# A change to a kernel

A Trainium2 kernel in Tile. Each change is traced through the code before it is run; then its result is given, and at the end why.

## The inputs

From the reference program:

~~~python
D_MODEL = 1024
BATCH = 1
SEQ = 2048
DEPTH = 1
DEC_BATCH = 8
DEC_SEQ = 16
PAST_LEN = 2048
CHUNK = 64
Q_BLOCK = 128
N_MEM = 256
H_FOX = 8
DH_FOX = 64
H_RET = 4
DK_RET = 128
DV_RET = 256
H_MEM = 4
DH_MEM = 128
W_FOX = H_FOX * DH_FOX
W_RET_QK = H_RET * DK_RET
W_RET_V = H_RET * DV_RET
W_MEM = H_MEM * DH_MEM
N_BRANCH = 3
D_IN = 4 * W_FOX + H_FOX + 2 * W_RET_QK + 2 * W_RET_V + 2 * W_MEM + N_BRANCH * D_MODEL
FORGET_BIAS = 3.0
ROPE_BASE = 10000.0
EPS = 1e-6
kernel_name = 'hybrid_fox_retention_memory_stream_step'
_drawn_inputs = setup_inputs
def setup_inputs(seed: int = 0) -> dict:
    key = jax.random.key(seed)
    ks = jax.random.split(key, 24)
    f32 = jnp.float32
    def nrm(k, shape, scale):
        return jax.random.normal(k, shape, f32) * scale
    return {
        'x_prompt': nrm(ks[0], (BATCH, SEQ, D_MODEL), 1.0),
        'x_sample': nrm(ks[1], (DEC_BATCH, DEC_SEQ, D_MODEL), 1.0),
        'mem_prompt': nrm(ks[2], (BATCH, N_MEM, D_MODEL), 1.0),
        'cache_fox_k': nrm(ks[3], (DEPTH, DEC_BATCH, PAST_LEN, H_FOX, DH_FOX), 1.0),
        'cache_fox_v': nrm(ks[4], (DEPTH, DEC_BATCH, PAST_LEN, H_FOX, DH_FOX), 1.0),
        'cache_fox_logf': jax.nn.log_sigmoid(FORGET_BIAS + nrm(ks[5], (DEPTH, DEC_BATCH, PAST_LEN, H_FOX), 1.0)),
        'state_ret': nrm(ks[6], (DEPTH, DEC_BATCH, H_RET, DK_RET, DV_RET), 0.5),
        'cache_mem_k': nrm(ks[7], (DEPTH, DEC_BATCH, N_MEM, H_MEM, DH_MEM), 1.0),
        'cache_mem_v': nrm(ks[8], (DEPTH, DEC_BATCH, N_MEM, H_MEM, DH_MEM), 1.0),
        'g_norm': 1.0 + nrm(ks[9], (DEPTH, D_MODEL), 0.02),
        'g_mem_norm': 1.0 + nrm(ks[10], (DEPTH, D_MODEL), 0.02),
        'w_in': nrm(ks[11], (DEPTH, D_MODEL, D_IN), D_MODEL ** -0.5),
        'b_f': FORGET_BIAS + nrm(ks[12], (DEPTH, H_FOX), 0.1),
        'b_merge': nrm(ks[13], (DEPTH, N_BRANCH * D_MODEL), 0.02),
        'g_fox_q': 1.0 + nrm(ks[14], (DEPTH, DH_FOX), 0.02),
        'g_fox_k': 1.0 + nrm(ks[15], (DEPTH, DH_FOX), 0.02),
        'g_mem_q': 1.0 + nrm(ks[16], (DEPTH, DH_MEM), 0.02),
        'g_mem_k': 1.0 + nrm(ks[17], (DEPTH, DH_MEM), 0.02),
        'w_mem_kv': nrm(ks[18], (DEPTH, D_MODEL, 2 * W_MEM), D_MODEL ** -0.5),
        'w_p_fox': nrm(ks[19], (DEPTH, W_FOX, D_MODEL), W_FOX ** -0.5),
        'w_p_ret': nrm(ks[20], (DEPTH, W_RET_V, D_MODEL), W_RET_V ** -0.5),
        'w_p_mem': nrm(ks[21], (DEPTH, W_MEM, D_MODEL), W_MEM ** -0.5),
        'w_out': nrm(ks[22], (DEPTH, D_MODEL, D_MODEL), D_MODEL ** -0.5),
    }
def setup_inputs(seed=0):
    import zlib
    import numpy as np
    out = dict(_drawn_inputs(seed))
    spreads = {}
    factors = {'cache_fox_logf': 17.244,
     'g_mem_norm': 2.919,
     'b_merge': 8.0,
     'g_fox_q': 24.06,
     'g_fox_k': 9.161,
     'g_mem_q': 8.0,
     'g_mem_k': 2.909}
    for name, (base, spread) in spreads.items():
        noise = np.random.default_rng([zlib.crc32(name.encode()), seed]).standard_normal(out[name].shape)
        drawn = base * np.exp(spread * noise) if base else spread * noise
        out[name] = __import__('jax').numpy.asarray(drawn.astype(out[name].dtype))
    for name, factor in factors.items():
        out[name] = (out[name] * factor).astype(out[name].dtype)
    return out
~~~

## The kernel

This version passes the check below. Parts that the changes do not touch are left out, as marked.

~~~python
from contextlib import ExitStack
import numpy as np
import concourse.bass as bass
import concourse.tile as tile
from concourse import mybir
from concourse._compat import with_exitstack
F32 = mybir.dt.float32
F32R = mybir.dt.float32r
BF16 = mybir.dt.bfloat16
I32 = mybir.dt.int32
AF = mybir.ActivationFunctionType
ALU = mybir.AluOpType
# ... lines 13 to 15 left out
P = 128
D = 1024
EPS = 1e-6
SEQ = 2048
NB, TS = 8, 16
# ... lines 21 to 27 left out
SAMPLE = 16
THIRDS = [((0, 1, 2), (3, 4, 5)), ((6, 7, 8), (9, 10, 11)), ((12, 13), (14, 15))]
OUT_W = {2: 256, 3: 512, 4: 512}
# ... lines 31 to 35 left out
def _consts():
# ... lines 37 to 54 left out
    half = 64
# ... lines 56 to 62 left out
def body(ctx: ExitStack, tc: tile.TileContext, a, o, stop=99):
    nc = tc.nc
    V, S, G, T = nc.vector, nc.scalar, nc.gpsimd, nc.tensor
    S.preload_act_table_set("exp_and_others")
    cp = ctx.enter_context(tc.tile_pool(name="const", bufs=1))
    sp = ctx.enter_context(tc.tile_pool(name="small", bufs=3))
    dr = ctx.enter_context(tc.tile_pool(name="dram", bufs=1, space=DRAM))
    ps = {}
    def psum_pools(stack, **bufs):
        ps.clear()
        for n, k in bufs.items():
            ps[n] = stack.enter_context(tc.tile_pool(name="ps_" + n, bufs=k, space=PSUM))
    def psum_more(stack, side, **bufs):
        for n, k in bufs.items():
            ps[n] = stack.enter_context(tc.tile_pool(name="ps_" + n, bufs=k, space=PSUM, side=side))
    banks = []
    def pmm():
        n = banks.pop(0)
        banks.append(n)
        return ps[n].tile([P, 512], F32, name=n)
    def ptp(dt=F32):
        return ps["tp"].tile([P, 512], dt, name="tp")
# ... lines 85 to 90 left out
    def pdt(dt=F32):
        return ps["tp"].tile([P, 512], dt, name="tp")
# ... lines 93 to 110 left out
    def constants():
# ... lines 112 to 116 left out
        nc.sync.dma_start(gq, a["g_fox_q"].partition_broadcast(P))
        V.tensor_scalar(gq, gq, 0.125, None, ALU.mult)
        nc.sync.dma_start(gk, a["g_fox_k"].partition_broadcast(P))
        nc.sync.dma_start(gmq, a["g_mem_q"].partition_broadcast(P))
        nc.sync.dma_start(gmk, a["g_mem_k"].partition_broadcast(P))
        nc.sync.dma_start(bfb, a["b_f"].partition_broadcast(P))
# ... lines 123 to 150 left out
    def f32(t):
        return t.bitcast(F32)
    def dma(out, in_):
        nc.sync.dma_start(out, in_)
    def rsqrt(ms, n, scale):
        v = sp.tile([P, 16], F32, name="rs_v")[:, :n]
        y = sp.tile([P, 16], F32, name="rs_y")[:, :n]
        t = sp.tile([P, 16], F32, name="rs_t")[:, :n]
        V.tensor_scalar(v, ms, scale, EPS, ALU.mult, ALU.add)
        V.tensor_scalar(y.bitcast(I32), v.bitcast(I32), -0.5, 1597463007.0, ALU.mult, ALU.add)
        for _ in range(3):
            V.tensor_tensor(t, y, y, ALU.mult)
            V.scalar_tensor_tensor(t, t, -0.5, v, ALU.mult, ALU.mult)
            V.scalar_tensor_tensor(y, t, 1.5, y, ALU.add, ALU.mult)
        return y
    def split(h, l, src, eng=None):
        if eng is None:
            S.copy(h, src)
        else:
            eng.tensor_copy(h, src)
        V.tensor_tensor(l, src, f32(h), ALU.subtract)
    def wload_plain(wp, src, chunks, cols, eng=None):
        wh = wp.tile([P, 2048], F32R, name="wh")
        wl = wp.tile([P, 2048], F32R, name="wl")
        n = chunks * cols
        whv = wh[:, :n].rearrange("p (c n) -> p c n", n=cols)
        wlv = wl[:, :n].rearrange("p (c n) -> p c n", n=cols)
        sv = src.rearrange("(c p) n -> p c n", p=P)
        hc = chunks // 2
        for i in range(2):
            raw = wp.tile([P, 1024], F32, name="wraw")
            rv = raw[:, :hc * cols].rearrange("p (c n) -> p c n", n=cols)
            dma(rv, sv[:, i * hc:(i + 1) * hc])
            S.copy(whv[:, i * hc:(i + 1) * hc], rv)
            (eng if eng and i else V).tensor_tensor(wlv[:, i * hc:(i + 1) * hc], rv, f32(whv[:, i * hc:(i + 1) * hc]), ALU.subtract)
        return whv, wlv
    def mm3(out, lh, ll, rh, rl, first, last):
        T.matmul(out, lh, rh, start=first, stop=False)
        T.matmul(out, lh, rl, start=False, stop=False)
        T.matmul(out, ll, rh, start=False, stop=last)
    A11, A12, A22, S1, S2, S3, S4 = range(7)
    B11, B21, B22, T1, T2, T3, T4 = range(7)
    BLOCKS = {B11: (0, 0), B21: (1, 0), B22: (1, 1)}
    WR, WO, RAW = 5, 5, 4
    def projection(hp, wp, pw):
        ho = [[hp.tile([P, 4, 384], F32R, name=f"ho{k}{i}") for i in range(2)] for k in range(7)]
        def norm(srcs, gt, start=None):
            n = len(srcs)
            ms = sp.tile([P, 2], F32, name="n_ms")
            xs = [pw.tile([P, D], F32, name="x") for _ in srcs]
            for x, src in zip(xs, srcs):
                dma(x, src)
            if start:
                start()
            for i, x in enumerate(xs):
                z = pw.tile([P, D], BF16, name="hll")
                S.activation(z, x, AF.Square, accum_out=ms[:, i:i + 1])
            r = rsqrt(ms[:, :n], n, 1.0 / D)
            for i, x in enumerate(xs):
                V.scalar_tensor_tensor(x, x, r[:, i:i + 1], gt, ALU.mult, ALU.mult)
            return xs
        def xT(x, half):
            p = ptp()
            for j in range(4):
                c = 4 * half + j
                T.transpose(p[:, j * P:(j + 1) * P], x[:, c * P:(c + 1) * P], ident)
            return p.rearrange("p (c t) -> p c t", t=P)
        def put(k, cs, src, eng=None):
            h, l = ho[k][0][:, :, cs], ho[k][1][:, :, cs]
            S.copy(h, src)
            (eng or V).tensor_tensor(l, src, f32(h), ALU.subtract)
        def a_sums(p11, p21, p12, p22, cs, w):
            def tmp(nm):
                return pw.tile([P, 512], F32, name=nm).rearrange("p (c t) -> p c t", c=4)[:, :, :w]
            a11, a21, s = tmp("hlh"), tmp("hll"), tmp("hlh")
            b = p11()
            S.copy(a11, b)
            put(A11, cs, b)
            b = p21()
            S.copy(a21, b)
            b = p22()
            V.tensor_tensor(s, b, a21, ALU.add)
            put(A22, cs, b)
            G.tensor_tensor(a21, a11, a21, ALU.subtract)
            put(S1, cs, s)
            G.tensor_tensor(s, s, a11, ALU.subtract)
            put(S3, cs, a21, G)
            put(S2, cs, s)
            b = p12()
# ... lines 240 to 250 stand in the diff
                S.copy(v[half], xT(x, half))
            a_sums(lambda: v[0][:, :, :64], lambda: v[0][:, :, 64:], lambda: v[1][:, :, :64], lambda: v[1][:, :, 64:],
# ... lines 253 to 274 stand in the diff
                        t = block(*BLOCKS[k])
                    else:
                        t = raw()
                        dma(t, sums[k])
                    yield put_w(t, V)
                return
            r = {k: block(*BLOCKS[k]) for k in (B11, B21)}
            r12, r22 = block(0, 1), block(1, 1)
            def total(k, out, x, y, op):
                G.tensor_tensor(out, x, y, op)
                if sums:
                    dma(sums[k], out)
                return out
            yield put_w(r[B11], V)
            t3 = total(T3, raw(), r22, r12, ALU.subtract)
            t1 = total(T1, r12, r12, r[B11], ALU.subtract)
            t2 = total(T2, r[B11], r[B11], t3, ALU.add)
            yield put_w(r[B21], V)
            yield put_w(t2, V)
            t4 = total(T4, r[B21], r[B21], t2, ALU.subtract)
            yield put_w(t1, V)
            yield put_w(t3, G)
            yield put_w(r22, V)
            yield put_w(t4, G)
        def bank(n, w):
            return ps[n].tile([P, 512], F32, name=n)[:, :w]
        def prod(out, lh, ll, rh, rl, first, last):
            for c in range(4):
                T.matmul(out, lh(c), rh(c), start=first and c == 0, stop=False, skip_group_check=True)
                T.matmul(out, lh(c), rl(c), start=False, stop=False, skip_group_check=True)
                T.matmul(out, ll(c), rh(c), start=False, stop=last and c == 3, skip_group_check=True)
        def unit(mm, w, sink):
            t = {}
            def keep(nm):
                t[nm] = pw.tile([P, 384], F32, name="kp", bufs=6)[:, :w]
                S.copy(t[nm], t["a"])
            def p0():
                t["a"] = bank("a", w)
                mm(t["a"], A11, 0, True, False)
                keep("c1")
            def p1():
                b = bank("b", w)
                mm(b, A12, 1, True, True)
                sink(0, 0, b, t["c1"])
            def p2():
                mm(t["a"], S2, 2, False, False)
                keep("u2")
            def p3():
                t["c"] = bank("b", w)
                mm(t["c"], S1, 3, True, False)
            def p4():
                mm(t["a"], S3, 4, False, False)
                keep("u3")
                sink(1, 1, t["c"], t["u3"])
            def p5():
                mm(t["c"], S4, 5, False, True)
                sink(0, 1, t["c"], t["u2"])
            def p6():
                mm(t["a"], A22, 6, False, True)
                sink(1, 0, t["a"], None)
            return [p0, p1, p2, p3, p4, p5, p6]
        def natural(i, ops, w, done):
            t = {}
            cs = slice(i * P, (i + 1) * P)
            def mm(out, ka, k, first, last):
                prod(out, lambda c: ho[ka][0][:, c, cs], lambda c: ho[ka][1][:, c, cs],
                     lambda c: ops[k][0][:, c], lambda c: ops[k][1][:, c], first, last)
            def sink(r, n, in0, in1):
                if "raw" not in t:
                    t["raw"] = pw.tile([P, 1040], F32, name="raw", bufs=RAW)[:, :4 * w].rearrange("p (t n) -> p t n", t=2)
                d = t["raw"][:, r, n * w:(n + 1) * w]
                if in1 is None:
                    S.copy(d, in0)
                else:
                    V.tensor_tensor(d, in0, in1, ALU.add)
            return unit(mm, w, sink), lambda: done(t["raw"])
        def natural_sample(ops, w, done):
            t = {}
            cs = slice(256, 384)
            def mm(out, ka, k, first, last):
                prod(out, lambda c: ho[ka][0][:, c, cs], lambda c: ho[ka][1][:, c, cs],
                     lambda c: ops[k][0][:, c], lambda c: ops[k][1][:, c], first, last)
            def p0():
                t["a"] = bank("a", w)
                mm(t["a"], A11, 0, True, False)
                t["c1"] = pw.tile([P, 384], F32, name="kp", bufs=6)[:, :w]
                S.copy(t["c1"], t["a"])
            def p1():
                b = bank("b", w)
                mm(b, A12, 1, True, True)
                t["raw"] = pw.tile([P, 1040], F32, name="raw", bufs=RAW)
                V.tensor_tensor(t["raw"][:, :w], b, t["c1"], ALU.add)
            def p3():
                mm(t["a"], A11, 3, False, False)
            def p5():
                mm(t["a"], A12, 5, False, True)
                S.copy(t["raw"][:, w:2 * w], t["a"])
            return [p0, p1, None, p3, None, p5, None], lambda: done(t["raw"][:, :2 * w].unsqueeze(1))
        def rows(dst, ts, w, c0=0):
            v = dst[:, c0:c0 + w].rearrange("(s p) c -> p s c", p=P)
            return v[:, ts[0]:ts[0] + 1] if len(ts) == 1 else v[:, ts[0]:ts[1] + 1:ts[1] - ts[0]]
        def out_rows(name, ts, w):
            if ts[0] == SAMPLE:
                return o[name + "_s"].unsqueeze(1)
            return rows(o[name + "_p"], ts, w)
        def headnorm(raw, n, nh, dh, gt):
            flat = raw[:, :n * 512]
            sq = pw.tile([P, 1024], F32, name="x")
            S.activation(sq[:, :n * 512], flat, AF.Square)
            k = n * nh
            ms = sp.tile([P, 16], F32, name="hn_ms")[:, :k]
            V.tensor_reduce(ms, sq[:, :n * 512].rearrange("p (k d) -> p k d", d=dh), AX.X, ALU.add)
            r = rsqrt(ms, k, 1.0 / dh)
            r3 = flat.rearrange("p (k d) -> p k d", d=dh)
            G.tensor_tensor(r3, r3, gt.unsqueeze(1).broadcast_to([P, k, dh]), ALU.mult)
            V.tensor_tensor(r3, r3, r.unsqueeze(2).broadcast_to([P, k, dh]), ALU.mult)
        def store_T(raw, n, ts, dH, dL):
            for i in range(n):
# ... lines 393 to 395 left out
                h = pw.tile([P, 512], F32R, name="hlh")
                l = pw.tile([P, 512], F32R, name="hll")
# ... lines 398 to 401 left out
        later = []
        clock = [0]
        def put_off(g):
            later.append((clock[0] + 3, g))
        def n512(raw, n):
            return raw.rearrange("p t n -> p (t n)")
        def do_qk(which, gt, dH, dL):
            def f(raw, n, ts):
                headnorm(n512(raw, n), n, 8, 64, gt)
# ... lines 411 to 417 left out
        def do_v(raw, n, ts):
            dma(out_rows("fv", ts, 512), raw[:, :, :512])
            for i in range(n):
                vt = pw.tile([P, 1024], F32R, name="x").rearrange("p (h d) -> p h d", h=8)
                r3 = raw[:, i, :512].rearrange("p (h d) -> p h d", d=64)
                S.copy(vt[:, :, :64], r3)
                V.tensor_tensor(vt[:, :, 64:], r3, f32(vt)[:, :, :64], ALU.subtract)
                dma(f32(vhl)[ts[i] * P:(ts[i] + 1) * P], f32(vt))
                V.tensor_tensor(zf[:, ts[i]], raw[:, i, 512:520], bfb, ALU.add)
        def do_rope(which, dst):
            def f(raw, n, ts):
                flat = n512(raw, n)
                if which == "k":
                    so = K_KS + (4 if ts[0] == SAMPLE else 0)
                    x4 = flat.rearrange("p (t h d) -> p t h d", t=n, h=4)
                    G.tensor_tensor(x4, x4, kc[:, so:so + 4].unsqueeze(1).unsqueeze(3).broadcast_to([P, n, 4, P]), ALU.mult)
                rt = pw.tile([P, 2, 192], F32, name="hll")[:, :n]
                dma(rt, rows(a["rope"], ts, 192))
                rb = pw.tile([P, 1024], F32, name="x")[:, :n * 512]
                b5 = rb.rearrange("p (s h k d) -> p s h k d", s=n, k=2, d=64)
                x5 = flat.rearrange("p (s h k d) -> p s h k d", s=n, k=2, d=64)
                for k in range(2):
                    G.tensor_tensor(b5[:, :, :, k], x5[:, :, :, 1 - k],
# ... lines 441 to 443 left out
                V.tensor_tensor(flat, flat, rb, ALU.add)
                dma(rows(dst, ts, 512), raw)
            return f
        def do_rv(gi):
            def f(raw, n, ts):
                dma(rows(rvd, ts, 512, gi * 512), raw)
            return f
        def do_rg(gi):
            def f(raw, n, ts):
                flat = n512(raw, n)
                t = pw.tile([P, 1024], F32, name="x")[:, :n * 512]
                S.activation(t, flat, AF.Tanh, scale=0.5)
                V.scalar_tensor_tensor(flat, t, 1.0, flat, ALU.add, ALU.mult)
                dma(rows(rgd, ts, 512, gi * 512), raw)
            return f
        def tgroup(ops, third, evac):
            N = 320 if len(third[0]) == 2 else 384
            units = []
            for f in range(2):
                fs = slice(f * P, (f + 1) * P)
                def mm(out, ka, k, first, last, fs=fs):
                    prod(out, lambda c: ops[k][0][:, c, fs], lambda c: ops[k][1][:, c, fs],
                         lambda c: ho[ka][0][:, c, :N], lambda c: ho[ka][1][:, c, :N], first, last)
                units.append((unit(mm, N, lambda t, n, in0, in1, f=f: evac(in0, in1, n * 256 + f * P, third, t)), None))
            return units
        def store_f(dst, r0, third, t, tile_):
            m = len(third[t]) * P
            c = third[t][0] * P
            dma(dst[r0:r0 + P, c:c + m], tile_[:, :m])
# ... lines 473 to 486 stand in the diff
                store_f(dst, r0, third, t, th)
            return ev
# ... lines 489 to 495 stand in the diff
                else:
                    V.tensor_tensor(z, in0, in1, ALU.add)
                    S.activation(z, z, AF.Tanh, scale=0.5, bias=bm[:, fc:fc + 1])
                store_f(gtd, gi * 512 + r0, third, t, z)
            return ev
        gn = pw.tile([P, D], F32, name="gn", bufs=1)
        def do_mk(raw, n, ts):
            headnorm(n512(raw, n), n, 4, 128, gmk)
            dma(rows(o["mk_p"], ts, 512), raw)
            put_off(lambda: store_T(raw, n, ts, mkH, mkL))
        def do_mv(raw, n, ts):
            dma(rows(o["mv_p"], ts, 512), raw)
            dma(rows(mvd, ts, 512), raw)
        win = a["w_in"]
        nat = {
            "fk": (C_FK, do_qk("k", gk, ktH, ktL)), "fq": (C_FQ, do_qk("q", gq, qtH, qtL)), "fv": (C_FV, do_v),
            "rk": (C_RK, do_rope("k", rkd)), "rq": (C_RQ, do_rope("q", rqd)),
            "rv0": (C_RV, do_rv(0)), "rv1": (C_RV + 512, do_rv(1)), "rg0": (C_RG, do_rg(0)), "rg1": (C_RG + 512, do_rg(1)),
            "mq": (C_MQ, do_mq),
        }
        fm = {"fg": (C_FG, silu_evac(fgd)), "mg": (C_MG, silu_evac(mgd))}
        for g6 in range(6):
            fm[f"gl{g6}"] = (C_GL + g6 * 512, gate_evac(g6))
        order = ["rv0", "fk", "gl0", "fq", "gl1", "fv", "gl2", "rk", "gl3", "rq", "gl4", "mq", "gl5", "mg", "fg", "rg0", "rg1", "rv1"]
# ... lines 520 to 548 stand in the diff
                    u = [natural(i, ops, w, fn_of(fn, 2, ts)) for i, ts in enumerate(tp)]
# ... lines 550 to 596 stand in the diff
    psum_pools(stage, a=3, b=3, tp=2)
    with tc.tile_pool(name="hp", bufs=1) as hp, tc.tile_pool(name="w", bufs=2) as wp, tc.tile_pool(name="pw", bufs=2) as pw:
        projection(hp, wp, pw)
    stage.close()
    def forget(fp):
        w = NSLOT * 8
        zz = zf.rearrange("p s h -> p (s h)")
        def st(nm):
            return fp.tile([P, NSLOT * 8], F32, name=nm)
        e, u, wv, w2, q = st("ls_e"), st("ls_u"), st("ls_w"), st("ls_w2"), st("ls_q")
        V.scalar_tensor_tensor(u, zz, -1.0, zz, ALU.mult, ALU.max)
        S.activation(e, u, AF.Exp, scale=-1.0)
        V.tensor_scalar(u, e, 2.0, None, ALU.add)
        V.reciprocal(u, u)
# ... lines 611 to 613 left out
        for j in range(7, 0, -1):
            V.scalar_tensor_tensor(q, q, 1.0 / (2 * j + 1), w2, ALU.add, ALU.mult)
        V.scalar_tensor_tensor(q, q, 1.0, wv, ALU.add, ALU.mult)
        lf = fp.tile([P, NSLOT, 8], F32, name="lf")
        V.tensor_scalar(u, zz, 0.0, None, ALU.min)
        V.scalar_tensor_tensor(lf.rearrange("p s h -> p (s h)"), q, -2.0, u, ALU.mult, ALU.add)
        dma(o["logf_p"].rearrange("(s p) h -> p s h", p=P), lf[:, :16])
        V.tensor_copy(lfs, lf[:, SAMPLE])
        dma(o["logf_s"], lfs)
        dma(lfd, lfs)
        def row(nm, dt=F32):
            return fp.tile([8, SEQ], dt, name=nm)
        yield
        one = row("ra", F32R)
        G.memset(f32(one), 1.0)
# ... lines 629 to 632 left out
        for i in range(16):
# ... lines 634 to 636 left out
            if i % 4 == 3:
                S.copy(lr[:, (i // 4) * 512:(i // 4 + 1) * 512], p[:8, :])
        yield
        V.tensor_tensor_scan(cr, lr, lr, 0.0, ALU.add, ALU.bypass)
        ch = row("ra", F32R)
        S.copy(ch, cr)
        V.tensor_tensor(cl, cr, f32(ch), ALU.subtract)
        dma(f32(crq)[:, 0], f32(ch))
        dma(f32(crq)[:, 1], f32(cl))
        for r, t, nm in ((2, ch, "rb"), (3, cl, "rc")):
            ng = row(nm, F32R)
# ... lines 648 to 650 left out
    def wave(units, skew=1):
        live, units, step = [], list(units), 0
        while live or units:
            if units and step % skew == 0:
                live.append(units.pop(0))
            step += 1
            for u in list(live):
                try:
                    next(u)
                except StopIteration:
                    live.remove(u)
            yield
    def paced(g, n, total):
        for _ in g:
            yield total / n
    def weave(*streams):
        live = [[g, 0.0, n] for g, n in streams]
        while live:
            s = min(live, key=lambda v: v[1] / v[2])
            try:
                s[1] += next(s[0]) or 1
            except StopIteration:
# ... lines 673 to 685 left out
    def ret_parts(rw, q, k, v):
# ... lines 687 to 690 left out
        for src, dst in ((q, qt), (k, kt)):
            p = ptp()
            for h in range(4):
                T.transpose(p[:, h * P:(h + 1) * P], src[:, h * P:(h + 1) * P], ident)
            S.copy(dst, p)
        S.copy(qh, qt)
        G.tensor_tensor(ql, qt, f32(qh), ALU.subtract)
        knh = rw.tile([P, 512], F32R, name="knh")
        knl = rw.tile([P, 512], F32R, name="knl")
        S.copy(knh, k)
        G.tensor_tensor(knl, k, f32(knh), ALU.subtract)
        vh = rw.tile([P, 1024], F32R, name="vh")
        vl = rw.tile([P, 1024], F32R, name="vl")
        S.copy(vh, v)
        G.tensor_tensor(vl, v, f32(vh), ALU.subtract)
        return qt, kt, qh, ql, knh, knl, vh, vl
    def ret_scores(rw, qt, kt, mask, nm="sm"):
        sc = prm()
        for h in range(4):
            c = slice(h * P, (h + 1) * P)
            T.matmul(sc[:, c], kt[:, c], qt[:, c], start=True, stop=True)
        sm = rw.tile([P, 512], F32, name=nm, bufs=1)
        V.tensor_tensor(sm, sc, mask, ALU.mult)
        smh = rw.tile([P, 512], F32R, name="smh")
        sml = rw.tile([P, 512], F32R, name="sml")
        S.copy(smh, sm)
# ... lines 717 to 732 stand in the diff
            hc = slice(h * 256, (h + 1) * 256)
            G.tensor_scalar(g[:, hc], g[:, hc], sa[:, h:h + 1], 0.5, ALU.mult, ALU.mult)
            V.scalar_tensor_tensor(y[:, hc], ob[:, h], mv[:, h, 0:1], g[:, hc], ALU.subtract, ALU.mult)
        return y
    def ret_store(rw, y, t):
        for k2 in range(2):
            p = ptp()
            for j in range(4):
                c = 4 * k2 + j
                T.transpose(p[:, j * P:(j + 1) * P], y[:, c * P:(c + 1) * P], ident)
            yt = rw.tile([P, 4, P], F32, name="yt")
            S.copy(yt, p.rearrange("p (c t) -> p c t", t=P))
            dma(ind[512 + k2 * 512:512 + (k2 + 1) * 512, t * P:(t + 1) * P].rearrange("(c p) t -> p c t", p=P), yt)
    def retention(rp, rw):
        cur = [None, None, None]
        mask = rp.tile([P, 512], F32, name="rmask")
        def unit(t):
# ... lines 750 to 758 left out
            for h2 in range(2):
# ... lines 760 to 767 left out
                S.copy(ob[:, 2 * h2:2 * h2 + 2], op.rearrange("p (h v) -> p h v", h=2))
            sn = rw.tile([P, 4, 256], F32, name="st")
            for h2 in range(2):
# ... lines 771 to 777 left out
                if t:
                    for i in range(2):
                        h = 2 * h2 + i
                        V.scalar_tensor_tensor(sn[:, h], so[:, h], GAMMA[h] ** P, u[:, i], ALU.mult, ALU.add)
                else:
                    S.copy(sn[:, hs], u)
# ... lines 784 to 794 left out
        def sample():
            q, k, v, g = ret_load(rw, SAMPLE)
# ... lines 797 to 803 left out
            for z in zs:
                G.memset(f32(z), 0.0)
            yield
            ob = rw.tile([P, 4, 256], F32, name="ob")
            for h2 in range(2):
# ... lines 809 to 815 left out
                if h2:
                    for z in zs:
                        for b in (NB - 2, NB - 1):
                            G.memset(f32(z)[:, b % 2, :, b * TS:(b + 1) * TS], 0.0)
                for b in range(NB):
                    bs = slice(b * TS, (b + 1) * TS)
# ... lines 822 to 826 left out
                    G.tensor_tensor(s0, s0, gpb[:, hs], ALU.mult)
                    zb = [z[:, b % 2] for z in zs]
                    for z, src in zip(zb, (qh, ql)):
                        if b >= 2:
                            V.memset(f32(z)[:, :, (b - 2) * TS:(b - 1) * TS], 0.0)
                        V.tensor_copy(z[:, :, bs], f32(src).rearrange("p (h l) -> p h l", h=4)[:, hs, bs])
                    zk = rw.tile([P, 2, 256], F32R, name="kt")
                    for z, src in ((zk[:, 0], knh), (zk[:, 1], knl)):
                        V.tensor_scalar(z, f32(src)[:, h2 * 256:(h2 + 1) * 256], kc[:, K_BM + b:K_BM + b + 1], None, ALU.mult)
# ... lines 836 to 844 left out
                    V.tensor_tensor(sn, up.rearrange("p (h v) -> p h v", h=2), s0, ALU.add)
                    dma(o["ret_state_s"][b][hs].rearrange("h k v -> k h v"), sn)
                    yield
                S.copy(ob[:, hs], op.rearrange("p (h v) -> p h v", h=2))
            y = ret_norm(rw, ob, g, kc[:, K_DQ + 4:K_DQ + 8])
            yield
            ret_store(rw, y, SAMPLE)
        yield from wave([unit(t) for t in range(16)] + [sample()])
    def chunks(n):
        out, k = [], 0
        while n - k > 0:
            r = n - k
            w = min(r, 512)
            out.append((k, w))
            k += w
        return out
    def softmax_scale(nmx, l, f, nq, ncx, name):
# ... lines 862 to 864 left out
        nm = sp.tile([P, 2], F32, name=name + "nm")[:, :nq]
        V.tensor_reduce(nm, nmx, AX.X, ALU.min)
        V.tensor_tensor(f, nm.unsqueeze(2).broadcast_to([P, nq, ncx]), nmx, ALU.subtract)
        S.activation(f, f, AF.Exp)
        V.tensor_tensor(l, l, f, ALU.mult)
        V.tensor_reduce(nm, l, AX.X, ALU.add)
        V.reciprocal(nm, nm)
        V.tensor_tensor(f, f, nm.unsqueeze(2).broadcast_to([P, nq, ncx]), ALU.mult)
# ... lines 873 to 884 left out
    def load_k(pool, h, c):
        r = slice(h * 64, (h + 1) * 64)
        cs = slice(c * 512, (c + 1) * 512)
        ka = pool.tile([P, 512], F32R, name="ka")
        kb = pool.tile([68, 512], F32R, name="kb")
        vv = pool.tile([P, 4, P], F32R, name="vv")
        dma(f32(ka)[0:64], f32(ktH)[r, cs])
        dma(f32(ka)[64:128], f32(ktH)[r, cs])
        dma(f32(kb)[0:64], f32(ktL)[r, cs])
# ... lines 894 to 896 left out
    def fox(f0, fp, fw):
        kvs = {}
        nk, nq = [1], [0]
        def scores(h, b, st):
# ... lines 901 to 919 left out
            for ci in range(ncx):
                for j in range(2):
# ... lines 922 to 924 left out
                    last = ci == ncx - 1
                    ka, kb, _ = kv[ci]
# ... lines 927 to 940 left out
        def values(h, b, st):
# ... lines 942 to 948 left out
            def prep(k2):
                p = ptp()
                pv = p.rearrange("p (k t) -> p k t", k=2)
                ph = fw.tile([P, 2, 256], F32R, name="ph", bufs=5)
                pl = fw.tile([P, 2, 256], F32R, name="pl", bufs=5)
                for kk in range(2):
                    for j in range(2):
                        if k2 == b and kk == 1 and j == 0:
                            continue
                        T.transpose(pv[:, kk, j * P:(j + 1) * P], pts[j][2 * k2 + kk], ident)
                if k2 == b:
                    split(ph[:, 0], pl[:, 0], pv[:, 0])
                    split(ph[:, 1, P:], pl[:, 1, P:], pv[:, 1, P:])
                else:
                    split(ph, pl, pv)
                return ph, pl
# ... lines 965 to 978 left out
            bs = slice(base, base + 64)
# ... lines 980 to 996 left out
    def decode_fox(dp, dw):
# ... lines 998 to 1012 left out
        tp = dp.tile([P, P], F32, name="sufm")
# ... lines 1014 to 1042 left out
        for i in range(2):
            pair = [dp.tile([P, 4, 160], F32R, name=f"qb{i}{k}") for k in range(2)]
# ... lines 1045 to 1047 left out
        def unit(b):
# ... lines 1049 to 1054 left out
            cs = dw.tile([P, 16, 8], F32, name="cs")
# ... lines 1056 to 1072 left out
            for ci in range(5):
# ... lines 1074 to 1090 left out
                else:
                    w = 16
                    bs = slice(b * TS, (b + 1) * TS)
# ... lines 1094 to 1145 left out
            for g4 in range(4):
                c0 = 96 * g4 - 32 * (g4 % 2)
                T.matmul(p[:, c0:c0 + 64], os[:, g4 * P:(g4 + 1) * P], sumid, start=True, stop=True)
            pv = p[:, :384].rearrange("p (g c) -> p g c", g=4)
            bs = slice(b * TS, (b + 1) * TS)
# ... lines 1151 to 1153 left out
        yield from wave([unit(b) for b in range(NB)], 5)
        dma(ind[0:512, sl0].rearrange("(g p) t -> p g t", p=P), oT)
    def mem_prompt(dp, dw):
# ... lines 1157 to 1203 left out
        yield from wave([unit(b, h) for b in range(8) for h in range(4)])
    def decode_mem(dp, dw):
# ... lines 1206 to 1217 left out
        def unit(b):
            bs = slice(b * TS, (b + 1) * TS)
# ... lines 1220 to 1277 left out
        yield from wave([unit(b) for b in range(NB)])
# ... lines 1279 to 1286 left out
        for _ in g:
            pass
    def pools(stack, side, *names):
        return [stack.enter_context(tc.tile_pool(name=n, bufs=k, side=side)) for n, k in names]
    def out_block(b, n, wp, ip, op, ow, weng):
# ... lines 1292 to 1301 left out
        for dc in range(8):
            wH, wL = wload_plain(wp, a["w_p"][dc], 16, P, weng)
            gt = ow.tile([P, 3, OUT_W[n]], F32, name="gt")
# ... lines 1305 to 1318 left out
        for gi in range(4):
            wH, wL = wload_plain(wp, a["w_out"][:, gi * 256:(gi + 1) * 256], 8, 256, weng)
            cc = slice(gi * 256, (gi + 1) * 256)
            for i in range(n):
                t = b + i
                if t == SAMPLE:
                    xs, ys = a["x_sample"][:, cc], o["y_s"][:, cc]
                else:
                    xs, ys = a["x_prompt"][t * P:(t + 1) * P, cc], o["y_p"][t * P:(t + 1) * P, cc]
# ... lines 1328 to 1335 left out
    with ExitStack() as st3:
        wout = []
        def lane_left():
# ... lines 1339 to 1354 left out
            with ExitStack() as st:
                po, pw = pools(st, "left", ("op", 1), ("ow", 2))
# ... lines 1357 to 1370 left out
        psum_pools(st3, tp=3)
        run(weave((lane_right(), 1), (lane_left(), 1)))
        ip, = pools(st3, "right", ("oi", 1))
        po, pw = pools(st3, "left", ("op", 1), ("ow", 2))
# ... lines 1375 to 1414 left out
~~~

## The check

Each version is built for the chip and then run in the instruction-level simulator with its race detector on. The run must end, and the outputs must be finite and agree with the reference within bounds. A version can fail by a data race, a semaphore race, a deadlock, NaN or inf, wrong values, a read of memory that it has not written, or a refusal by the build. The simulator fills memory that was never written with NaN and refuses most reads of bytes that still belong to an earlier tile. Tile gives a tile its slot at its first write; tiles of one tag take their slots in the order in which the code first writes them, while other ready work may be reordered; a deadlock over slots is found when the kernel is built.

## Change 1, to the kernel above

~~~diff
--- before.py
+++ after.py
@@ -240,11 +240,46 @@
             put(A12, cs, b)
             V.tensor_tensor(s, b, s, ALU.subtract)
             put(S4, cs, s, G)
+        def scaled(tag, srcs, r, j, gt):
+            xs = [pw.tile([P, D], F32, name=tag) for _ in srcs]
+            for i, (x, src) in enumerate(zip(xs, srcs)):
+                dma(x, src)
+                V.scalar_tensor_tensor(x, x, r[:, j + i:j + i + 1], gt, ALU.mult, ALU.mult)
+            return xs
+        def a_parts(x1, x2, cs):
+            def tmp(nm):
+                return pw.tile([P, 512], F32, name=nm).rearrange("p (c t) -> p c t", c=4)
+            b = xT(x1, 0)
+            a11 = tmp("hlh")
+            S.copy(a11, b)
+            put(A11, cs, b)
+            yield
+            put(A12, cs, xT(x1, 1))
+            yield
+            b = xT(x2, 0)
+            a21 = tmp("hll")
+            S.copy(a21, b)
+            b = xT(x2, 1)
+            s1 = tmp("hlh")
+            V.tensor_tensor(s1, b, a21, ALU.add)
+            s2 = tmp("hll")
+            G.tensor_tensor(s2, s1, a11, ALU.subtract)
+            put(S2, cs, s2)
+            yield
+            put(S1, cs, s1)
+            G.tensor_tensor(a21, a11, a21, ALU.subtract)
+            yield
+            put(S3, cs, a21)
+            yield
+            V.tensor_tensor(s1, xT(x1, 1), s2, ALU.subtract)
+            put(S4, cs, s1)
+            yield
+            put(A22, cs, xT(x2, 1))
+            yield
         def norm_pair(src1, src2, gt, i, start=None):
             x1, x2 = norm([src1, src2], gt, start)
             a_sums(lambda: xT(x1, 0), lambda: xT(x2, 0), lambda: xT(x1, 1), lambda: xT(x2, 1), slice(i * P, (i + 1) * P), P)
-        def norm_sample(gt):
-            x, = norm([a["x_sample"]], gt)
+        def sample_parts(x):
             xs = pw.tile([P, 1024], F32, name="x").rearrange("p (k c t) -> p k c t", k=2, c=4)
             v = [xs[:, 0], xs[:, 1]]
             for half in range(2):
@@ -253,22 +288,56 @@
                    slice(256, 320), 64)
             put(A11, slice(320, 384), v[0][:, :, 64:])
             put(A12, slice(320, 384), v[1][:, :, 64:])
+        M21 = S1
+        def mem_parts(x1, x2):
+            cs = slice(0, P)
+            put(A11, cs, xT(x1, 0))
+            yield
+            put(A12, cs, xT(x1, 1))
+            yield
+            yield
+            put(M21, cs, xT(x2, 0))
+            yield
+            yield
+            yield
+            put(A22, cs, xT(x2, 1))
+            yield
+        def mem_product(src, c0, done):
+            d = pw.tile([P, 1040], F32, name="raw", bufs=RAW)[:, :1024].rearrange("p (t n) -> p t n", t=2)
+            cs = slice(0, P)
+            for nh in range(2):
+                banks_ = [bank("a", 256), bank("b", 256)]
+                for dh in range(2):
+                    w = plain(src, c0, dh, nh)
+                    for r, ka in enumerate(((A11, A12), (M21, A22))):
+                        k = ka[dh]
+                        prod(banks_[r], lambda c: ho[k][0][:, c, cs], lambda c: ho[k][1][:, c, cs],
+                             lambda c: w[0][:, c], lambda c: w[1][:, c], dh == 0, dh == 1)
+                S.copy(d[:, 0, nh * 256:(nh + 1) * 256], banks_[0])
+                V.tensor_copy(d[:, 1, nh * 256:(nh + 1) * 256], banks_[1])
+            done(d)
+        def wraw(w):
+            return wp.tile([P, 4, 260], F32, name="wr", bufs=WR)[:, :, :w]
+        def wblock(src, c0, w, dh, nh):
+            t = wraw(w)
+            dma(t, src[dh * 512:(dh + 1) * 512, c0 + nh * w:c0 + (nh + 1) * w].rearrange("(c p) n -> p c n", p=P))
+            return t
+        def wsplit(t, w, eng):
+            h = wp.tile([P, 4, 260], F32R, name="wh", bufs=WO)[:, :, :w]
+            l = wp.tile([P, 4, 260], F32R, name="wl", bufs=WO)[:, :, :w]
+            if eng is G:
+                G.tensor_scalar(h, t, 1.0, 1.0, ALU.mult, ALU.mult)
+            else:
+                S.copy(h, t)
+            eng.tensor_tensor(l, t, f32(h), ALU.subtract)
+            return h, l
         def operands(src, c0, w, sums, first):
             def raw():
-                return wp.tile([P, 4, 260], F32, name="wr", bufs=WR)[:, :, :w]
+                return wraw(w)
             def block(dh, nh):
-                t = raw()
-                dma(t, src[dh * 512:(dh + 1) * 512, c0 + nh * w:c0 + (nh + 1) * w].rearrange("(c p) n -> p c n", p=P))
-                return t
+                return wblock(src, c0, w, dh, nh)
             def put_w(t, eng):
-                h = wp.tile([P, 4, 260], F32R, name="wh", bufs=WO)[:, :, :w]
-                l = wp.tile([P, 4, 260], F32R, name="wl", bufs=WO)[:, :, :w]
-                if eng is G:
-                    G.tensor_scalar(h, t, 1.0, 1.0, ALU.mult, ALU.mult)
-                else:
-                    S.copy(h, t)
-                eng.tensor_tensor(l, t, f32(h), ALU.subtract)
-                return h, l
+                return wsplit(t, w, eng)
             if not first:
                 for k in (B11, B21, T2, T1, T3, B22, T4):
                     if k in BLOCKS:
@@ -473,14 +542,18 @@
             if len(third[0]) == 2:
                 c = SAMPLE * P + 64 * t
                 dma(dst[r0:r0 + P, c:c + 64], tile_[:, m:m + 64])
+        half = []
+        def gz(w):
+            if not half:
+                t = pw.tile([P, D], F32, name="gz")
+                half.extend((t[:, 512:], t[:, :512]))
+            return half.pop()[:, :w]
         def silu_evac(dst):
             def ev(in0, in1, r0, third, t):
                 w = in0.shape[-1]
-                z = pw.tile([P, 384], F32, name="gz", bufs=4)[:, :w]
-                th = pw.tile([P, 384], F32, name="gz", bufs=4)[:, :w]
-                if in1 is None:
-                    z = in0
-                else:
+                th = gz(w)
+                z = in0 if in1 is None else gz(w)
+                if in1 is not None:
                     V.tensor_tensor(z, in0, in1, ALU.add)
                 S.activation(th, z, AF.Tanh, scale=0.5)
                 V.scalar_tensor_tensor(th, th, 1.0, z, ALU.add, ALU.mult)
@@ -489,7 +562,7 @@
         def gate_evac(gi):
             def ev(in0, in1, r0, third, t):
                 w = in0.shape[-1]
-                z = pw.tile([P, 384], F32, name="gz", bufs=4)[:, :w]
+                z = gz(w)
                 fc = 4 * gi + r0 // P
                 if in1 is None:
                     S.activation(z, in0, AF.Tanh, scale=0.5, bias=bm[:, fc:fc + 1])
@@ -520,29 +593,38 @@
         def start():
             dma(ident, a["consts"][:, :P])
             dma(gn, a["g_norm"].partition_broadcast(P))
+        def tokens(t):
+            return a["x_sample"] if t == SAMPLE else a["x_prompt"][t * P:(t + 1) * P]
         def prep(i, pair):
-            norm_pair(*[a["x_prompt"][t * P:(t + 1) * P] for t in pair], gn, i, start if 0 in pair else None)
-        def prep_mem():
-            gm = pw.tile([P, D], F32, name="gn", bufs=1)
-            dma(gm, a["g_mem_norm"].partition_broadcast(P))
-            norm_pair(a["mem_prompt"][:P], a["mem_prompt"][P:], gm, 0)
+            norm_pair(*[tokens(t) for t in pair], gn, i, start if 0 in pair else None)
         def fn_of(fn, n, ts):
             return lambda raw: fn(raw, n, ts)
+        nexts = []
+        for third in THIRDS[1:]:
+            nexts.append([tokens(t) for pair in zip(*third) for t in pair] + ([tokens(SAMPLE)] if len(third[0]) == 2 else []))
+        nexts.append([a["mem_prompt"][:P], a["mem_prompt"][P:]])
+        roots = [pw.tile([P, 8], F32, name="nx_r", bufs=1), pw.tile([P, 8], F32, name="nx_s", bufs=1)]
+        msq = pw.tile([P, 8], F32, name="nx_ms", bufs=1)
+        def stats(ti, gi):
+            srcs = nexts[ti]
+            if 1 <= gi <= len(srcs):
+                x = pw.tile([P, D], F32, name="x")
+                dma(x, srcs[gi - 1])
+                z = pw.tile([P, D], BF16, name="hll")
+                S.activation(z, x, AF.Square, accum_out=msq[:, gi - 1:gi])
+            elif gi == len(srcs) + 2:
+                n = len(srcs)
+                V.tensor_copy(roots[ti % 2][:, :n], rsqrt(msq[:, :n], n, 1.0 / D))
         groups = []
         kept = {g: {k: dr.tile([P, 4, 260 if g == "fv" else 256], F32, name=f"sum_{g}{k}") for k in (T1, T2, T3, T4)} for g in order}
-        for third in THIRDS:
+        for ti, third in enumerate(THIRDS):
             tp = list(zip(*third))
             for gi, g in enumerate(order):
                 w = 260 if g == "fv" else 256
                 sums = kept[g]
-                preps = {}
-                if gi == 0:
-                    preps = {i: (lambda i=i, pair=pair: prep(i, pair)) for i, pair in enumerate(tp)}
-                    if len(third[0]) == 2:
-                        preps[2] = lambda: norm_sample(gn)
                 if g in fm:
                     c0, ev = fm[g]
-                    groups.append((win, c0, w, sums, third[0][0] == 0, lambda ops, third=third, ev=ev: tgroup(ops, third, ev), preps))
+                    groups.append((win, c0, w, sums, ti == 0, lambda ops, third=third, ev=ev: tgroup(ops, third, ev), ti, gi))
                     continue
                 c0, fn = nat[g]
                 def make(ops, tp=tp, fn=fn, w=w, third=third):
@@ -550,47 +632,116 @@
                     if len(third[0]) == 2:
                         u.append(natural_sample(ops, w, fn_of(fn, 1, (SAMPLE,))))
                     return u
-                groups.append((win, c0, w, sums, third[0][0] == 0, make, preps))
-        for gi, fn in enumerate((do_mk, do_mv)):
-            groups.append((a["w_mem_kv"], gi * 512, 256, None, True, lambda ops, fn=fn: [natural(0, ops, 256, fn_of(fn, 2, (0, 1)))],
-                           {} if gi else {0: prep_mem}))
+                groups.append((win, c0, w, sums, ti == 0, make, ti, gi))
         ready = []
+        mem = [(gi, nh, dh) for gi in range(2) for nh in range(2) for dh in range(2)]
         def supply():
-            for src, c0, w, sums, first, _, _ in groups:
+            for src, c0, w, sums, first, *_ in groups:
                 for p in operands(src, c0, w, sums, first):
                     ready.append(p)
                     yield
+            for gi, nh, dh in mem:
+                ready.append(wsplit(wblock(a["w_mem_kv"], gi * 512, 256, dh, nh), 256, V))
+                yield
         feed = supply()
-        used = 0
-        for n, (*_, make, preps) in enumerate(groups):
+        used = [0]
+        def take():
+            while len(ready) < used[0] + WO:
+                if next(feed, StopIteration) is StopIteration:
+                    break
+            used[0] += 1
+            return ready[used[0] - 1]
+        def plain(src, c0, dh, nh):
+            return take()
+        def tick():
+            clock[0] += 1
+            if later and later[0][0] <= clock[0]:
+                later.pop(0)[1]()
+        last = len(order) - 1
+        lag = (0, 1, 3)
+        gm = None
+        first_parts = None
+        for make, ti, gi in [g[5:] for g in groups]:
             ops = [None] * 7
             units = make(ops)
             nu = len(units)
-            if preps:
+            todo = {}
+            if gi == 0 and ti == 0:
                 steps = [(d - i, i) for d in range(7 + nu - 1) for i in range(nu) if 0 <= d - i < 7]
+                for i, pair in enumerate(zip(*THIRDS[0])):
+                    todo.setdefault(steps.index((0, i)), []).append(lambda i=i, pair=pair: prep(i, pair))
+            elif gi == 0:
+                steps = [(d - lag[i], i) for d in range(7 + lag[nu - 1]) for i in reversed(range(nu)) if 0 <= d - lag[i] < 7]
+                third, r = THIRDS[ti], roots[(ti - 1) % 2]
+                pairs = list(zip(*third))
+                def at(i, ahead, k, fn):
+                    todo.setdefault(max(0, steps.index((k, i)) - ahead), []).append(fn)
+                for k in range(2, 7):
+                    at(1, 3, k, lambda g=second: next(g))
+                if nu == 3 and len(pairs) == 3:
+                    third_ = {}
+                    def begin(pairs=pairs, r=r):
+                        third_["g"] = a_parts(*scaled("x", [tokens(t) for t in pairs[2]], r, 4, gn), slice(256, 384))
+                    todo.setdefault(0, []).append(begin)
+                    for k in range(7):
+                        at(2, 4, k, lambda: next(third_["g"]))
+                else:
+                    def begin(r=r):
+                        third_x.extend(scaled("x", [tokens(SAMPLE)], r, 4, gn))
+                    third_x = []
+                    todo.setdefault(0, []).append(begin)
+                    at(2, 3, 0, lambda: sample_parts(third_x[0]))
             else:
                 steps = [(k, i) for k in range(7) for i in range(nu)]
-            for k, i in steps:
-                if k == 0 and i in preps:
-                    preps[i]()
-                    if n == 0 and i == 0:
+            if gi == last:
+                r = roots[ti % 2]
+                if ti < 2:
+                    pairs = list(zip(*THIRDS[ti + 1]))
+                    src = [[tokens(t) for t in p] for p in pairs]
+                    nx = {}
+                    def begin(src=src, r=r):
+                        nx[0] = a_parts(*scaled("x", src[0], r, 0, gn), slice(0, P))
+                        nx[1] = scaled("gz", src[1], r, 2, gn)
+                    def begin1():
+                        nx[2] = a_parts(*nx[1], slice(P, 2 * P))
+                        next(nx[2])
+                    todo.setdefault(0, []).append(begin)
+                    for k in range(7):
+                        todo.setdefault(steps.index((k, 0)) + 1, []).append(lambda: next(nx[0]))
+                    todo.setdefault(steps.index((6, 1)) + 1, []).append(begin1)
+                else:
+                    nx = {}
+                    def begin(r=r):
+                        gm = pw.tile([P, D], F32, name="gn", bufs=1)
+                        dma(gm, a["g_mem_norm"].partition_broadcast(P))
+                        nx[0] = mem_parts(*scaled("x", nexts[2], r, 0, gm))
+                    todo.setdefault(0, []).append(begin)
+                    for k in range(7):
+                        todo.setdefault(steps.index((k, 0)) + 1, []).append(lambda: next(nx[0]))
+            seen = 0
+            for n, (k, i) in enumerate(steps):
+                for fn in todo.get(n, ()):
+                    fn()
+                    if gi == 0 and ti == 0 and n == 0:
                         next(feed)
                         constants()
                 if ops[k] is None:
-                    while len(ready) < used + WO:
-                        if next(feed, StopIteration) is StopIteration:
-                            break
-                    ops[k] = ready[used]
-                    used += 1
+                    ops[k] = take()
+                if n == 1:
+                    stats(ti, gi)
                 run_ = units[i][0][k]
                 if run_:
                     run_()
                 if i == nu - 1:
-                    clock[0] += 1
-                    if later and later[0][0] <= clock[0]:
-                        later.pop(0)[1]()
+                    tick()
                 if k == 6 and units[i][1]:
                     units[i][1]()
+            if gi == last and ti < 2:
+                next(nx[2])
+                second = nx[2]
+        for gi, fn in enumerate((do_mk, do_mv)):
+            mem_product(a["w_mem_kv"], gi * 512, fn_of(fn, 2, (0, 1)))
+            tick()
         while later:
             later.pop(0)[1]()
     stage = ExitStack()
@@ -717,16 +868,16 @@
         G.tensor_tensor(sml, sm, f32(smh), ALU.subtract)
         return smh, sml
     def ret_norm(rw, ob, g, dq, nm="y"):
-        bs = sp.tile([P, 4, 6], F32, name="bs")
-        mv = sp.tile([P, 4, 2], F32, name="mv")
+        bs = rw.tile([P, 4, 6], F32, name="bs")
+        mv = rw.tile([P, 4, 2], F32, name="mv")
         for h in range(4):
             V.bn_stats(bs[:, h], ob[:, h])
             V.bn_aggr(mv[:, h], bs[:, h])
-        v2 = sp.tile([P, 4], F32, name="gv")
+        v2 = rw.tile([P, 4], F32, name="gv")
         V.tensor_tensor(v2, mv[:, :, 1], dq, ALU.mult)
         V.tensor_tensor(v2, v2, dq, ALU.mult)
         r = rsqrt(v2, 4, 1.0)
-        sa = sp.tile([P, 4], F32, name="gsa")
+        sa = rw.tile([P, 4], F32, name="gsa")
         V.tensor_tensor(sa, r, dq, ALU.mult)
         y = rw.tile([P, 1024], F32, name=nm)
         for h in range(4):
~~~

### Trace

1. Hunks in order.
 - Hunk 1 adds `scaled` (tags "x"/"gz") and the generator `a_parts` (tags "hlh", "hll", PSUM "tp"). `norm_sample` becomes `sample_parts`.
 - Hunk 2 adds `mem_parts`, `mem_product` (banks "a", "b", tag "raw"), and lifts `wblock`/`wsplit` out of `operands`.
 - Hunks 3 and 4 replace four "gz" slots of 384 columns by `gz(w)`, halves of a [P, 1024] tile.
 - Hunk 5 adds `nexts`, `roots`, `msq`, `stats`, and records `ti, gi` in the groups.
 - Hunk 6 rewrites the driver: `take`, `tick`, `lag`, `todo`, and the generators `nx[0]`, `nx[2]`, `second`, `third_["g"]`.
 - Hunk 7 moves `ret_norm`'s small tiles from `sp` to `rw`.

2. How many parts does `a_parts` have, and do its advances match? The yields follow A11, A12, S2, (S1 and the a21 update), S3, S4, A22: seven. `nx[0]` gets `next` for k = 0..6, seven. `nx[2]` gets one in `begin1`, one after the loop, and five from `for k in range(2, 7)`, seven in all. Counts agree.

3. Does `nx[0]` overwrite operands of the last group too early? The group "rv1" has steps (k, i), and part k is put at index((k,0))+1. Unit 0 reads columns 0:128 of A11, A12, S2, S1, S3, S4, A22 at k = 0..6, and the parts write these in that same order. Each write is traced after its only remaining reader. `begin1` comes after (6,1), when unit 1 has read columns 128:256. Closed by those indices.

4. Are the statistics there in time? In third 0, `nexts[0]` has six sources, so `stats` fills `msq` at gi 1..6 and writes `roots[0]` at gi = 8. The last group uses `roots[ti % 2]` = `roots[0]`, and third 1 at gi = 0 uses `roots[(1 - 1) % 2]` = `roots[0]`. Third 1 has five sources and writes `roots[1]`, read as such. Columns 0, 2 and 4 match the pairs.

5. "gz": the gate groups pop one half per evacuation, 8 per group. The silu groups pop 2+2+2+1 = 7 per unit, 14 per group. Both are even, so no half is left over when `scaled("gz", ...)` takes both slots at the last group. The next "gz" user is "gl0" at gi = 2, after `second` has ended in gi = 0. Nothing wrong.

6. Steps of third 1, gi = 0. THIRDS[1] gives pairs (6,9), (7,10), (8,11), so nu = 3 and lag = (0,1,3), with i reversed:
 0 (0,0); 1 (0,1); 2 (1,0); 3 (1,1); 4 (2,0); 5 (0,2); 6 (2,1); 7 (3,0); 8 (1,2); 9 (3,1); 10 (4,0); 11 (2,2); 12 (4,1); 13 (5,0); 14 (3,2); 15 (5,1); 16 (6,0); 17 (4,2); 18 (6,1); 19 (5,2); 20 (6,2).
 Operands are first taken in order of k at 0, 2, 4, 7, 10, 13, 16. At index 4 seven operands have been supplied against five slots, and ops[0] is still to be read by (0,2) at index 5. That read does not depend on op 5 or 6, so the schedule can place it first.

7. Placement of the generator parts:
 - `at(1, 3, k)` for `second`: k=2 → 6-3 = 3; k=3 → 6; k=4 → 9; k=5 → 12; k=6 → 15.
 - `at(2, 4, k)` for the third pair: k=0 → 5-4 = 1; k=1 → 4; k=2 → 7; k=3 → 10; then 13, 15, 16.
 `second` has already run parts 1 and 2 in the previous group.

8. Do the "hlh" tiles fit? `tmp` is `pw.tile([P, 512], F32, name=nm)` without `bufs`, and `pw` has `bufs=2`: two slots. Call `second`'s tiles a11', s1' and the third pair's a11'', s1''.
 - Part 1 of `second` (third 0, last group): `S.copy(a11, b)` writes a11'. Its readers are `G.tensor_tensor(s2, s1, a11, ...)` in part 3 and `G.tensor_tensor(a21, a11, a21, ...)` in part 4. Slot one is held.
 - n = 1 of third 1: part 1 of the third pair writes a11''. `nx[0]` has ended, so slot two is free and gets taken. The readers of a11'' are in its own parts 3 and 4, at n = 7 and 10.
 - n = 3: part 3 of `second` does `s1 = tmp("hlh")` and `V.tensor_tensor(s1, b, a21, ALU.add)`. s1' is a third live "hlh".

9. Can either slot be released for s1'? a11' is released only after `s2 = s1 - a11`, which reads s1' itself: a cycle. a11'' is released only after the third pair's `s2 = s1 - a11`, which reads s1''. s1'' is first written at n = 7 in tag "hlh", behind s1'. Tiles of one tag take slots in code order, so s1'' waits for s1', which waits for a11''. Both ways close into a cycle. Reordering other ready work does not help, since the edges are true data reads and tag order.

10. Could a11'' be written after s1' on some schedule? The code writes a11'' at n = 1 and s1' at n = 3, so the order is fixed. Even with s1' first, s1' and a11' would fill both slots only in another program order. The cycle stands on every schedule.

11. Third 2 at gi = 0: `sample_parts` runs at `at(2, 3, 0)` = n 2, while `second` holds its a11'. `a_sums` takes "hlh" twice (a11 and s). Its `s` needs a slot. Its own a11 is read by `G.tensor_tensor(s, s, a11, ...)` after `s`, and `second`'s a11 waits for a later "hlh". That is a second cycle of the same kind.

12. "hll" in the same window: `second` takes a21' and s2' at n = 3, released through parts 5 and 6 (n = 9, 12). The third pair asks for a21'' at n = 7; `second` can free a21' in part 5 without it, so this only delays.

13. Remaining places. In `mem_product`, w comes in the order (nh, dh) that `mem` supplies; A11/A12 and M21/A22 are written by `mem_parts`, whose seven yields match the seven advances. `V.tensor_copy` from PSUM and `V.tensor_tensor(s1, xT(...), s2)` have one PSUM input, legal by the Trainium skill's PSUM page. `ret_norm`'s tiles are written before being read. "gz" grows by 8192-6144 = 2048 bytes per partition and `roots`/`msq` are tiny; the full total cannot be formed from the printed lines.

14. Weighing: the slot cycle on "hlh" at third 1, group 0, n = 3 is certain on every schedule and should be found when the kernel is built, before any simulation. The third 2 cycle lies behind it. An out-of-space refusal is only a faint possibility. The forecast is a deadlock.

Verdict before the run: it deadlocks (chance of passing: 4 in 100).

### Result

The version deadlocked.

~~~text
DeadlockException: Deadlock detected!
Tile gn_17973 (needed by I-17974, InstDMACopy from kernel.py::154) is waiting for a slot of tag 'gn' (without tag= or offset=, a tile's tag is its name) of pool 'pw' (bufs=1); all of that tag's slots are held by gn_130.
Tile x_6994 (needed by I-6995, InstDMACopy from kernel.py::154) is waiting for a slot of tag 'x' (without tag= or offset=, a tile's tag is its name) of pool 'pw' (bufs=2); all of that tag's slots are held by x_6536, x_6537.
Tile hlh_6620 (needed by I-6621, InstTensorTensor from kernel.py::264) is waiting for a slot of tag 'hlh' (without tag= or offset=, a tile's tag is its name) of pool 'pw' (bufs=2); all of that tag's slots are held by hlh_6511, hlh_6568.
Tile tp_6707 (needed by I-6708, InstMatmult from kernel.py::216) is waiting for a slot of tag 'tp' (without tag= or offset=, a tile's tag is its name) of pool 'ps_tp' (bufs=2); all of that tag's slots are held by tp_6615, tp_6700.
Tile wh_6720 (needed by I-6722, InstTensorCopy from kernel.py::331) is waiting for a slot of tag 'wh' (without tag= or offset=, a tile's tag is its name) of pool 'w' (bufs=5); all of that tag's slots are held by wh_6414, wh_6467, wh_6544, wh_6589, wh_6650.
Tile wr_7028 (needed by I-7029, InstDMACopy from kernel.py::154) is waiting for a slot of tag 'wr' (without tag= or offset=, a tile's tag is its name) of pool 'w' (bufs=5); all of that tag's slots are held by wr_6718, wr_6770, wr_6830, wr_6897, wr_6973.
If the tiles on a line above must be live at the same time, raise bufs= for their tag or give some of them another tag.
  line 1563, in kernel: nc = _build(arrays)
  line 1557, in _build: with tile.TileContext(nc, schedule_with_timeline_sim=True) as tc:
~~~

## Trying a fix

Step 8 found this fault, and step 11 its twin: hlh_6620, needed by I-6621, is s1'; hlh_6511 and hlh_6568 are a11' and a11''. A repair must shorten a11's life. Re-transposing it in part 3 serves both thirds without adding a slot to tag 'hlh'.

~~~diff
--- before.py
+++ after.py
@@ -250,11 +250,10 @@
             def tmp(nm):
                 return pw.tile([P, 512], F32, name=nm).rearrange("p (c t) -> p c t", c=4)
-            b = xT(x1, 0)
+            put(A11, cs, xT(x1, 0))
+            yield
+            put(A12, cs, xT(x1, 1))
+            yield
             a11 = tmp("hlh")
-            S.copy(a11, b)
-            put(A11, cs, b)
-            yield
-            put(A12, cs, xT(x1, 1))
-            yield
+            S.copy(a11, xT(x1, 0))
             b = xT(x2, 0)
             a21 = tmp("hll")
~~~

The "hlh" order becomes a11', s1', a11'', s1''. Part 4 of `second` frees a11'; its part 6 frees s1', needing one "tp" slot while the third pair holds only the other. In third 2 the sample finishes before `second` takes "hlh". No SBUF is added. The remaining risk is a later fault, in the memory product for instance, that the deadlock hid. A pass is likelier than not. Chance of passing: 77 in 100.

The patched version passed the check.

The pass confirms that the slot cycle is gone, in third 1 and in third 2, though the two were not tested apart; the patched version was not run on a chip. The patch cures the fault: every part of the change stays, and tag "hlh" keeps its two slots. It gives up storing `a11` in part 1, so each `a_parts` transposes `xT(x1, 0)` twice. That a repair must shorten the life of `a11` was too strict: the message also offers a larger `bufs=` for the tag or another tag for some of its tiles, and neither was tried.

## Why change 1 failed

The rule comes from the check as stated: a tile takes its slot at its first write, and tiles of one tag are first written in code order. A tile whose release needs a later tile of its tag must therefore leave that later tile a slot. With two slots, another user's tile may come in between only if it is freed without waiting for a later tile of that tag.

Before the change, `a_sums` ran whole for one pair after another, so its `a11` and `s` had the two slots to themselves.

With `a11` first written in part 3, beside `s1`, the two tiles of one generator again stand together in tag order.

On a chip. The build stops while the instructions are being ordered, so no program exists and nothing reaches a chip.

The trace in hindsight. Steps 8 and 9 decided it, and the build stopped on the tag and the tiles that they name. Recounted, and these hold: the 21-entry step list, the seven advances, the indices 3, 6, 9, 12, 15 and 1, 4, 7, 10, 13, 15, 16, and the "gz" growth of 2048 bytes.

Step 11's second cycle follows from the code but was not run on its own. In the patched version `sample_parts` writes both of its "hlh" tiles at step 2, before `second` writes its first at step 3, so that cycle is gone too.

The failing build stopped on slots. The patched version changes no pool, tag or tile size and was built, so the space doubt of step 13 is settled.

To carry over. When whole-tile preparation is split into generators that interleave, count per tag the tiles live across each pause. With two slots and a first tile that is freed only after the second is written, no other user of the tag may first write between those two, unless its tile is freed without waiting for a later tile of that tag.
